# A change to a kernel

A Trainium2 kernel in raw Bass. Each change is traced through the code before it is run; then its result is given, and at the end why.

## The inputs

From the reference program:

~~~python
D_MODEL = 2048
BATCH = 1
SEQ = 512
DEPTH = 2
DEC_BATCH = 8
DEC_SEQ = 8
PAST_LEN = 2048
PAGE_SIZE = 128
N_MIXERS = 2
NORM_EPS = 1e-6
DA_HEAD_DIM = 128
DA_V_DIM = 2 * DA_HEAD_DIM
DA_HEADS = D_MODEL // DA_V_DIM
DA_QK_WIDTH = DA_HEADS * 2 * DA_HEAD_DIM
DA_WIDTH = DA_HEADS * DA_V_DIM
DA_LAYER_INDEX = 1
LAMBDA_INIT = 0.8 - 0.6 * math.exp(-0.3 * (DA_LAYER_INDEX - 1))
Q_BLOCK = 128
RET_HEADS = 8
RET_K_DIM = D_MODEL // RET_HEADS
RET_V_DIM = 2 * RET_K_DIM
RET_QK_WIDTH = RET_HEADS * RET_K_DIM
RET_WIDTH = RET_HEADS * RET_V_DIM
RET_CHUNK = 128
ROPE_BASE = 10000.0
kernel_name = 'hybrid_diffattn_retention_step'
_drawn_inputs = setup_inputs
def setup_inputs(seed: int = 0) -> dict:
    key = jax.random.key(seed)
    ks = jax.random.split(key, 20)
    f = jnp.float32
    n_pages = PAST_LEN // PAGE_SIZE
    n_used = DEC_BATCH * n_pages
    n_phys = n_used + (n_used + 3) // 4
    in_attn = 2 * DA_QK_WIDTH + 2 * DA_WIDTH
    in_ret = 2 * RET_QK_WIDTH + 2 * RET_WIDTH
    def gain(k, n):
        return 1.0 + 0.05 * jax.random.normal(k, (n,), f)
    page_table = jax.random.permutation(ks[5], n_phys)[:n_used].reshape(DEC_BATCH, n_pages).astype(jnp.int32)
    return {
        'x_prompt': jax.random.normal(ks[0], (BATCH, SEQ, D_MODEL), f),
        'x_sample': jax.random.normal(ks[1], (DEC_BATCH, DEC_SEQ, D_MODEL), f),
        'cache_k': jax.random.normal(ks[2], (n_phys, PAGE_SIZE, DA_HEADS, 2 * DA_HEAD_DIM), f),
        'cache_v': jax.random.normal(ks[3], (n_phys, PAGE_SIZE, DA_HEADS, DA_V_DIM), f),
        'page_table': page_table,
        'state_ret': 0.5 * jax.random.normal(ks[4], (DEC_BATCH, RET_HEADS, RET_K_DIM, RET_V_DIM), f),
        'norm_pre_attn': gain(ks[6], D_MODEL),
        'w_in_attn': jax.random.normal(ks[7], (D_MODEL, in_attn), f) * D_MODEL ** -0.5,
        'lambda_q1': 0.1 * jax.random.normal(ks[8], (DA_HEAD_DIM,), f),
        'lambda_k1': 0.1 * jax.random.normal(ks[9], (DA_HEAD_DIM,), f),
        'lambda_q2': 0.1 * jax.random.normal(ks[10], (DA_HEAD_DIM,), f),
        'lambda_k2': 0.1 * jax.random.normal(ks[11], (DA_HEAD_DIM,), f),
        'subln_w_attn': gain(ks[12], DA_V_DIM),
        'w_out_attn': jax.random.normal(ks[13], (DA_WIDTH, D_MODEL), f) * DA_WIDTH ** -0.5,
        'norm_post_attn': gain(ks[14], D_MODEL),
        'norm_pre_ret': gain(ks[15], D_MODEL),
        'w_in_ret': jax.random.normal(ks[16], (D_MODEL, in_ret), f) * D_MODEL ** -0.5,
        'w_out_ret': jax.random.normal(ks[17], (RET_WIDTH, D_MODEL), f) * RET_WIDTH ** -0.5,
        'norm_post_ret': gain(ks[18], D_MODEL),
    }
def setup_inputs(seed=0):
    import zlib
    import numpy as np
    out = dict(_drawn_inputs(seed))
    spreads = {}
    factors = {}
    for name, (base, spread) in spreads.items():
        noise = np.random.default_rng([zlib.crc32(name.encode()), seed]).standard_normal(out[name].shape)
        drawn = base * np.exp(spread * noise) if base else spread * noise
        out[name] = jnp.asarray(drawn.astype(out[name].dtype))
    for name, factor in factors.items():
        out[name] = (out[name] * factor).astype(out[name].dtype)
    return out
~~~

## The kernel

This version passes the check below. Parts that the changes do not touch are left out, as marked.

~~~python
import concourse.bass as bass
from concourse import mybir
from contextlib import ExitStack
import math
import numpy as np
D = 2048
SEQ = 512
NB, NQ = 8, 8
SMP = NB * NQ
T = SEQ + SMP
HALF = T // 2
PAST, PAGE = 2048, 128
# ... lines 13 to 17 left out
KT = D // 128
CH = 4
NCH = KT // CH
TILES = [(t, min(128, T - 128 * t)) for t in range(5)]
MASKED = -1e30
HC = 128 + 128 + 64 + 64 + 8 + 1 + 2
# ... lines 24 to 35 left out
    row = np.arange(SMP)
# ... lines 37 to 49 left out
    rope = np.concatenate([np.cos(ang), np.sin(ang)], 1)
# ... lines 51 to 68 left out
class Stage:
    def __init__(self, kind, /, **a):
        self.kind, self.a, self.upto = kind, a, {}
def adds(s):
# ... lines 73 to 80 stand in the diff
        i = a["i"]
        return {**({"w_used": 1} if i % 8 == 7 else {}), **({"proj0_full": 1} if i == 27 else {})}
    if k == "evacuate":
# ... lines 84 to 99 stand in the diff
        "scores": {"full4": 1, "full5": 1, "drained4": 1, "drained5": 1, "max_ready": 1, "exp_ready": 1, "p_ready": 1},
        "p_transpose": {"full7": 1, "drained7": 1},
        "pv": {"full7": 1, "drained7": 1, "o_var": 1, "o_rstd": 1, "o_normed": 1},
# ... lines 103 to 145 left out
def project_step(out, i0, w, cols, coef, kinds, inserts, n0, last, krow=0):
    for i in range(32):
        n = n0 * NCH + i // 8
        if i % 8 == 0 and n == 0:
            for m in (0, 1):
                out.append(Stage("load_w", slot=m, **i0(m)))
            out.append(Stage("split_w", slot=0))
            out.append(Stage("load_w", slot=0, **i0(2)))
        for s in inserts.get(i, []):
            out.append(s)
        out.append(Stage("project", i=i))
        if i % 8 == 2 and not (last and i // 8 == NCH - 1):
            out.append(Stage("split_w", slot=(n + 1) % 2))
            if i0(n + 3) is not None:
                out.append(Stage("load_w", slot=(n + 1) % 2, **i0(n + 3)))
        if i == 28:
            out.append(Stage("evacuate", cb=0, **kinds))
    for s in inserts.get(32, []):
        out.append(s)
    out.append(Stage("evacuate", cb=1, **kinds))
# ... lines 166 to 192 left out
def merge(*ds):
    out = {}
    for d in ds:
        for i, s in d.items():
            out.setdefault(i, []).extend(s)
    return out
def attention_pair(first, project, last=False):
# ... lines 200 to 210 left out
        return dict(w="in0", row=c * CH, cols=(s % 4) * D + (s // 4) * 256, coef=512)
    for s in range(8):
        hh, kind = divmod(s, 4)
        ins = {}
# ... lines 215 to 235 left out
    if project:
        out.append(Stage("carry"))
# ... lines 238 to 256 stand in the diff
    cols = [(0, 256), (D, 256), (2 * D, 512), (2 * D + 256, 512), (4 * D, 512), (4 * D + 256, 512)]
    cols[4], cols[5] = (2 * D + 2 * D, 512), (2 * D + 2 * D + 256, 512)
    def chunk(n):
# ... lines 260 to 262 left out
        return dict(w="in1", row=c * CH, cols=cols[s][0], coef=cols[s][1])
    for s in range(6):
        ins = {}
        if s in (3, 4):
# ... lines 267 to 280 stand in the diff
    for t in range(5):
        out.append(Stage("gate", t=t))
        out.append(Stage("store_ret", t=t))
# ... lines 284 to 293 stand in the diff
        return Segment([Stage("relay_area")] + stages)
# ... lines 295 to 315 left out
def hybrid_step_kernel(nc, x_prompt, x_sample, cache_k, cache_v, page_table, state_ret, norm_pre_attn, w_in_attn,
# ... lines 317 to 321 left out
    MUL, ADD, SUB, MAX = ALU.mult, ALU.add, ALU.subtract, ALU.max
    segs, sem_names = plan()
# ... lines 324 to 326 left out
    gated0_d = nc.dram_tensor("gated_attention", (D, T), f32, kind="Internal").ap()
    gated1_d = nc.dram_tensor("gated_retention", (2 * D, T), f32, kind="Internal").ap()
    x1_d = nc.dram_tensor("x_between_layers", (T, D), f32, kind="Internal").ap()
    weights = {"in0": w_in_attn, "in1": w_in_ret, "out0": w_out_attn, "out1": w_out_ret}
    weights = {k: v.rearrange("(k p) n -> p k n", p=128) for k, v in weights.items()}
    gated = {"out0": gated0_d.rearrange("(k p) t -> p k t", p=128), "out1": gated1_d.rearrange("(k p) t -> p k t", p=128)}
    ck = cache_k.rearrange("n s h d -> n s (h d)")
    cv = cache_v.rearrange("n s h d -> n s (h d)")
    xp, xs = x_prompt.rearrange("b s d -> (b s) d"), x_sample.rearrange("b s d -> (b s) d")
# ... lines 336 to 342 left out
    ctx = ExitStack()
    with ctx:
        def sb(name, shape, dt=f32):
            return ctx.enter_context(nc.sbuf_tensor(name, shape, dt))
        XH, XL = sb("XH", [128, KT, T], f32r), sb("XL", [128, KT, T], f32r)
        WR = sb("WR", [128, 2, CH, 256])
# ... lines 349 to 351 left out
        wpre = sb("wpre", [128, 2, KT])
# ... lines 353 to 359 left out
        used = [0]
        def lay(name, shape, dt=f32):
            n = int(np.prod(shape[1:]))
            lo = used[0]
            used[0] += n
            assert used[0] <= AREA, (name, used[0])
            a = area[0:shape[0], lo:lo + n]
            if dt is not f32:
                a = a.bitcast(dt)
            if len(shape) == 3:
                a = a.rearrange("p (a b) -> p a b", a=shape[1])
            if len(shape) == 4:
                a = a.rearrange("p (a b c) -> p a b c", a=shape[1], b=shape[2])
            return a
# ... lines 374 to 393 left out
        used[0] = 0
        rope, hc = lay("rope_sb", [128, 2 * T]), lay("hc", [128, HC])
# ... lines 396 to 399 left out
        qd, kd, sT = lay("qd", [128, 2, 128]), lay("kd", [128, 256]), lay("sT", [128, 128])
        qz, kz, gt = lay("qz", [128, 2, T]), lay("kz", [SMP, NB, 256]), lay("gt", [128, 2, 4 * 128])
# ... lines 402 to 410 stand in the diff
        wpost_in, wpost_free = ctx.enter_context(nc.semaphore("wpost_in")), ctx.enter_context(nc.semaphore("wpost_free"))
        rows_in = ctx.enter_context(nc.semaphore("rows_in"))
        rope_in = ctx.enter_context(nc.semaphore("rope_in"))
        setup_done = ctx.enter_context(nc.semaphore("setup_done"))
        lam_exp = ctx.enter_context(nc.semaphore("lam_exp"))
        lam_dot = ctx.enter_context(nc.semaphore("lam_dot"))
        starts_done = ctx.enter_context(nc.semaphore("starts_done"))
        sp_passed = ctx.enter_context(nc.semaphore("sp_passed"))
        pe_passed = ctx.enter_context(nc.semaphore("pe_passed"))
        chain_sem = {e: ctx.enter_context(nc.semaphore(f"{e}_order")) for e in ("dve", "act", "pool")}
# ... lines 421 to 434 left out
            def done(self, name):
                v = self.start[name] + self.stage.upto.get(name, 0)
                if name in self.seg.total and self.seg.times > 1:
                    v = self.i * self.seg.total[name] + v
                return v
            def before(self, name):
                return self.done(name) - self.own.get(name, 0)
# ... lines 442 to 454 left out
            def link(self, ins):
                self.n += 1
                ins.then_inc(self.sem, 1)
                v = self.start + self.n
                if self.seg is not None and self.seg.times > 1:
                    v = self.i * self.ROOM + v
                self.eng.wait_ge(self.sem, v)
        def run(eng, cnt, order, do):
            for seg in segs:
                def body(i):
                    cnt.enter(seg, i)
                    if order:
                        order.enter(seg, i)
                    for s in seg.stages:
                        f = do.get(s.kind)
                        if f:
                            cnt.at(s)
                            f(i + seg.first if seg.times > 1 else seg.first, **s.a)
                    if order:
                        order.leave()
                if seg.times > 1:
                    with eng.Fori(0, seg.times) as i:
                        body(i)
                else:
                    body(0)
                cnt.leave()
                if order:
                    order.left()
# ... lines 483 to 490 left out
                eng.nop().then_inc(sem[n], START[n])
# ... lines 492 to 498 stand in the diff
        block = ctx.enter_context(nc.Block())
        @block.sync
        def _(sp):
# ... lines 502 to 507 left out
            with nc.allow_non_contiguous_dma("small vectors, once"):
                for n, w in enumerate((norm_pre_attn, norm_pre_ret)):
                    sp.dma_start(wpre[:, n, :], w.rearrange("(k p) -> p k", p=128)).then_inc(const_in, 16)
                sp.dma_start(subln[:], subln_w_attn.rearrange("(e p) -> p e", p=128)).then_inc(const_in, 16)
            for n, v in enumerate((lambda_q1, lambda_k1, lambda_q2, lambda_k2)):
                sp.dma_start(njunk[:, n * 128:(n + 1) * 128], v.partition_broadcast(128)).then_inc(const_in, 16)
            sp.wait_ge(page_table_in, 16)
            def stand_apart():
                if c.seg.times > 1:
                    sp.sem_inc(sp_passed, 1)
            def load_w(g, slot, w, row, cols, coef):
                sp.wait_ge(sem["w_lo"], c.before("w_lo"))
# ... lines 520 to 532 stand in the diff
                    stand_apart()
                    page = sp.value_load(pt[0:1, b * PAGES + p:b * PAGES + p + 1], min_val=0, max_val=src.shape[0] - 1)
# ... lines 535 to 544 left out
            def row_tables(g):
# ... lines 546 to 560 left out
            def load_rope(g):
                sp.dma_start(rope[:], rope_d).then_inc(rope_in, 16)
            def load_state(g, b):
                for n in ("full6", "drained4", "drained5", "full5"):
                    sp.wait_ge(sem[n], c.before(n))
                    stand_apart()
# ... lines 567 to 590 stand in the diff
            begin(pe, PE_NAMES)
# ... lines 592 to 597 left out
            def tr(out, a, n=128):
                return nc.tensor.matmul(out, a, ident[0:n, 0:n], start=True, stop=True, is_transpose=True, skip_group_check=True)
            def project(g, i):
                chunk, cb, k = i // 8, (i // 4) % 2, i % 4
                slot, kt = chunk % 2, chunk * CH + k
                if i % 8 == 0:
                    pe.wait_ge(sem["w_lo"], c.before("w_lo"))
                if i == 0:
                    pe.wait_ge(sem["x_lo"], c.before("x_lo"))
# ... lines 607 to 679 left out
                pe.wait_ge(sem["e_rows"], c.before("e_rows"))
# ... lines 681 to 755 left out
            def rs_state(g, b):
# ... lines 757 to 764 left out
            def rs_out(g):
                pe.wait_ge(sem["full5"], c.before("full5"))
                pe.nop().then_inc(sem["full6"], 1)
            def gate(g, t):
# ... lines 769 to 772 left out
                pe.sem_inc(pe_passed, 1)
# ... lines 774 to 801 stand in the diff
            def copy(out, in_, scale=1.0):
                return nc.scalar.activation(out, in_, ACT.Copy, scale=scale)
# ... lines 804 to 808 left out
            def split_w(g, slot):
                act.wait_ge(sem[f"w_in{slot}"], c.before(f"w_in{slot}"))
# ... lines 811 to 820 stand in the diff
                act.wait_ge(sem[full], c.before(full))
                if kind == "+":
                    return
                f, extra = ACT.Copy, None
                if kind == "g":
                    act.wait_ge(sem["drained7"], c.before("drained7"))
                    act.wait_ge(sem["carried"], c.before("carried"))
                    dst, f, extra = sg[:, cb, :], ACT.Silu, sgN[:, hh * 2 + cb, :]
                elif kind == "gr":
                    for n in ("drained4", "drained5"):
                        act.wait_ge(sem[n], c.before(n))
                    dst, f = rsg[:, hh * 2 + cb, :], ACT.Silu
                elif kind in ("q", "k"):
# ... lines 834 to 837 left out
                    dst = (qT if kind == "q" else kT)[hh][:, cb, :]
# ... lines 839 to 865 left out
                        ins.then_inc(sem["exp_ready"], 1)
                        act.wait_ge(sem["exp_ready"], c.done("exp_ready"))
# ... lines 868 to 912 left out
                nc.scalar.activation(sN[:], sN[:], ACT.Exp, bias=ebias[:, 4:5], accum_out=lsum[:, 4:5]).then_inc(sem["e_rows"], 1)
                act.wait_ge(sem["e_rows"], c.done("e_rows"))
# ... lines 915 to 937 left out
            def rs_out(g):
# ... lines 939 to 941 left out
            def store_state_p(g):
# ... lines 943 to 945 left out
            def store_state(g, b):
# ... lines 947 to 950 left out
            def store_ret(g, t):
                n, R = 4 + t % 2, TILES[t][1]
# ... lines 953 to 996 stand in the diff
        @block.vector
        def _(dve):
            c, o = Count(), Order(dve, "dve")
            v = nc.vector
            def variance(ss, n):
                return v.tensor_scalar(ss, ss, 1.0 / n, EPS, MUL, ADD)
# ... lines 1003 to 1007 left out
            for n in range(2):
                o.link(v.tensor_tensor_reduce(out=njunk[:, 512:640], in0=njunk[:, n * 256:n * 256 + 128],
                                              in1=njunk[:, n * 256 + 128:n * 256 + 256], scale=1.0, scalar=0.0, op0=MUL, op1=ADD,
                                              accum_out=small[:, n:n + 1]))
# ... lines 1012 to 1015 left out
            v.tensor_scalar(subln[:], subln[:], 1.0 - LAMBDA_INIT, None, MUL).then_inc(setup_done, 1)
            dve.wait_ge(setup_done, 2)
            o.start = o.n
            def row_tables(g):
# ... lines 1020 to 1022 left out
                o.link(v.memset(qrow[:], 0.0))
            def split_w(g, slot):
# ... lines 1025 to 1034 stand in the diff
                    full = "w_used" if cb else "proj0_full"
                    dve.wait_ge(sem[full], c.before(full))
                    dst = yT[:, hh * 2 + cb, :]
                    o.link(v.tensor_tensor(dst[:, 0:HALF], bank[2 * cb][:, 0:HALF], dst[:, 0:HALF], ADD))
                    v.tensor_tensor(dst[:, HALF:T], bank[2 * cb + 1][:, 0:HALF], dst[:, HALF:T], ADD).then_inc(sem[f"proj{cb}_drained"], 1)
# ... lines 1040 to 1056 left out
                dve.wait_ge(sem["exp_ready"], c.done("exp_ready"))
# ... lines 1058 to 1076 left out
                dve.wait_ge(sem["proj0_drained"], c.before("proj0_drained"))
                dve.wait_ge(sem["proj1_drained"], c.before("proj1_drained"))
# ... lines 1079 to 1124 left out
                dve.wait_ge(sem["e_rows"], c.done("e_rows"))
# ... lines 1126 to 1154 left out
            def carry(g):
                for n in ("proj0_drained", "proj1_drained", "drained7", "full6", "full7"):
                    dve.wait_ge(sem[n], c.before(n))
                for hh in range(2):
                    o.link(v.tensor_copy(qS[:, 2 * hh:2 * hh + 2, :], qT[hh][:, :, SEQ:T]))
                    o.link(v.tensor_copy(kS[:, 2 * hh:2 * hh + 2, :], kT[hh][:, :, SEQ:T]))
# ... lines 1161 to 1166 stand in the diff
                dve.wait_ge(rope_in, 16)
                for n in ("full4", "full5"):
                    dve.wait_ge(sem[n], c.before(n))
                dst = (rqT, rkT)[which]
# ... lines 1171 to 1178 left out
            def ret_scores(g, c_):
# ... lines 1180 to 1204 left out
            def ret_norm(g, t):
                R = TILES[t][1]
# ... lines 1207 to 1209 left out
                variance(rst[0:R, 0:1], 512).then_inc(sem["o_var"], 1)
                dve.wait_ge(sem["o_var"], c.done("o_var"))
                dve.wait_ge(sem["o_rstd"], c.done("o_rstd"))
                v.tensor_scalar(oN[0:R, t, :], oN[0:R, t, :], rst[0:R, 1:2], None, MUL).then_inc(sem["o_normed"], 1)
                dve.wait_ge(sem["o_normed"], c.done("o_normed"))
            def rs_scores(g):
                dve.wait_ge(sem["full6"], c.before("full6"))
# ... lines 1217 to 1223 stand in the diff
                                           hc[:, 256:320].rearrange("p (b i) -> p b i", i=8), MUL))
                dve.wait_ge(sem["full5"], c.done("full5"))
# ... lines 1226 to 1233 left out
            def rs_state(g, b):
                dve.wait_ge(sem[f"state_out{b % 2}"], c.before(f"state_out{b % 2}"))
                for e in range(2):
                    dve.wait_ge(sem[f"full{4 + e}"], c.done(f"full{4 + e}"))
                    cols = slice(e * 512, (e + 1) * 512)
                    v.scalar_tensor_tensor(out=Sout[:, b % 2, cols], in0=Sin[:, b % 3, cols], scalar=hc[:, 394:395],
                                           in1=bank[4 + e][:, :], op0=MUL, op1=ADD).then_inc(sem[f"drained{4 + e}"], 1)
                    dve.wait_ge(sem[f"drained{4 + e}"], c.done(f"drained{4 + e}"))
            def gate(g, t):
                n, R = 4 + t % 2, TILES[t][1]
                for m in ("proj0_drained", "proj1_drained", f"gt_out{t % 2}"):
                    dve.wait_ge(sem[m], c.before(m))
                dve.wait_ge(sem[f"full{n}"], c.done(f"full{n}"))
                v.tensor_tensor(gt[:, t % 2, :].rearrange("p (k t) -> p k t", k=4)[:, :, 0:R],
# ... lines 1248 to 1289 stand in the diff
            begin(pool, POOL_NAMES)
# ... lines 1291 to 1294 left out
            def rsqrt(out, a, name, R=128, n=1):
                nc.gpsimd.tensor_tensor(out, a, power[0:R, 0:n], ALU.pow).then_inc(sem[name], 1)
            def pv(g, hp, qb, back):
                pool.wait_ge(sem["o_var"], c.done("o_var"))
                rsqrt(pst[:, 7:8], pst[:, 6:7], "o_rstd")
            def sample_end(g):
                pool.wait_ge(sem["drained7"], c.done("drained7"))
                rsqrt(rsS[:], rsS[:], "s_rstd", n=128)
            def ret_norm(g, t):
# ... lines 1304 to 1318 stand in the diff
_OUTS = [(1, SEQ, D), (NB, NQ, D), (1, SEQ, HEADS, 256), (1, SEQ, HEADS, 256), (1, HEADS, 256, 512),
         (NB, NQ, HEADS, 256), (NB, NQ, HEADS, 256), (NB, HEADS, 256, 512)]
def kernel(**inputs):
# ... lines 1322 to 1327 left out
    for name in _INS:
        a = _np.ascontiguousarray(inputs[name])
        arrays[f"in_{name}"] = a
        args.append(nc.dram_tensor(f"in_{name}", a.shape, _mybir.dt.from_np(a.dtype), kind="ExternalInput").ap())
    for i, shape in enumerate(_OUTS):
        args.append(nc.dram_tensor(f"out_{i}", shape, _mybir.dt.float32, kind="ExternalOutput").ap())
# ... lines 1334 to 1336 left out
~~~

## The check

Each version is built for the chip and then run in the instruction-level simulator with its race detector on. The run must end, and the outputs must be finite and agree with the reference within bounds. A version can fail by a data race, a semaphore race, a deadlock, NaN or inf, wrong values, a read of memory that it has not written, or a refusal by the build. The simulator fills memory that was never written with NaN and refuses most reads of bytes that still belong to an earlier tile.

## Change 1, to the kernel above

~~~diff
--- before.py
+++ after.py
@@ -73,8 +73,10 @@
     k, a = s.kind, s.a
     if k in ("relay_area", "load_rope", "row_tables"):
         return {}
-    if k == "load_w" or k == "load_g":
+    if k == "load_w":
         return {f"w_in{a['slot']}": 16}
+    if k == "load_g":
+        return {"gated_in": 16}
     if k == "split_w" or k == "split_g":
         return {"w_hi": 1, "w_lo": 1}
     if k == "project":
@@ -84,16 +86,13 @@
         return {f"proj{a['cb']}_drained": 1}
     if k == "rope":
         return {"rotated": 1}
-    if k == "norm_tile":
-        st = a["stage"]
-        out = {"x_in": 16}
-        if st:
-            out |= {"y_full": 1, "y_drained": 1, "y_var": 1, "y_rstd": 1, "x_sum": 1}
-        if st < 2:
-            out |= {"x_var": 1, "x_rstd": 1, "x_normed": 1, "xt_full": 1, "x_hi": 1, "x_lo": 1}
-        return out
+    if k == "y_tile":
+        return {f"x_in{a['t'] % 2}": 16, "y_full": 1, "y_sq": 1, "y_var": 1, "y_rstd": 1, "y_used": 1, "x_sum": 1}
+    if k == "x_tile":
+        return {**({} if a["stage"] else {f"x_in{a['t'] % 2}": 16}),
+                "x_sq": 1, "x_var": 1, "x_rstd": 1, "x_normed": 1, "xt_full": 1, "x_hi": 4, "x_lo": 1}
     if k == "store_x":
-        return {"x_out": 16}
+        return {f"x_out{a['t'] % 2}": 16}
     table = {
         "load_bias_prompt": {"bias_prompt_in": 16}, "load_bias_sample": {"bias_sample_in": 16},
         "load_head": {"head_in": 16},
@@ -238,19 +237,16 @@
     return out
 def outer_projection(w, krow, add):
     out = []
-    for k in range(2):
-        out.append(Stage("load_g", slot=k, layer=w, row=krow + k))
-    for k in range(KT):
-        out.append(Stage("split_g", slot=k % 2, kt=k))
-        if k + 2 < KT:
-            out.append(Stage("load_g", slot=k % 2, layer=w, row=krow + k + 2))
+    for k in range(0, KT, CH):
+        out.append(Stage("load_g", layer=w, row=krow + k, kt=k))
     def chunk(n):
         if n >= 8 * NCH:
             return None
         s, c = divmod(n, NCH)
         return dict(w=w, row=krow + c * CH, cols=s * 256, coef=0)
     for s in range(8):
-        project_step(out, chunk, w, 0, 0, dict(kind="+" if add else "y", hh=s), {}, s, s == 7)
+        project_step(out, chunk, w, 0, 0, dict(kind="+" if add else "y", hh=s),
+                     {8 * n: [Stage("split_g", kt=n * CH + k) for k in range(CH)] for n in range(NCH)} if s == 0 else {}, s, s == 7)
     return out
 def retention_head():
     out = [Stage("load_head")] + [Stage("load_state", b=b) for b in range(3)]
@@ -267,14 +263,14 @@
             ins = merge(ins, {2 + 2 * j: [Stage("natural", what="r", hh=s - 3, j=j)] for j in range(3)})
         if s == 4:
             for c in range(4):
-                ins = merge(ins, {8 + 6 * c: [Stage("ret_scores", c=c)], 10 + 6 * c: [Stage("ret_out", c=c)],
-                                  12 + 6 * c: [Stage("ret_state", c=c)], min(32, 14 + 6 * c): [Stage("ret_norm", t=c)]})
+                ins = merge(ins, {8 + 6 * c: [Stage("ret_scores", c=c)], 11 + 6 * c: [Stage("ret_out", c=c)],
+                                  12 + 6 * c: [Stage("ret_state", c=c)], 13 + 6 * c: [Stage("ret_norm", t=c)]})
         if s == 5:
-            ins = merge(ins, {0: [Stage("store_state_p"), Stage("rs_scores")], 3: [Stage("rs_intra")]})
+            ins = merge(ins, {0: [Stage("store_state_p"), Stage("rs_scores")], 7: [Stage("rs_intra")]})
             for b in range(NB):
-                ins = merge(ins, {4 + 3 * b: [Stage("rs_state", b=b)],
-                                  6 + 3 * b: [Stage("store_state", b=b)] + ([Stage("load_state", b=b + 3)] if b + 3 < NB else [])})
-            ins = merge(ins, {27: [Stage("rs_out")], 28: [Stage("ret_norm", t=4)]})
+                ins = merge(ins, {8 + 5 * b // 2: [Stage("rs_state", b=b)],
+                                  10 + 5 * b // 2: [Stage("store_state", b=b)] + ([Stage("load_state", b=b + 3)] if b + 3 < NB else [])})
+            ins = merge(ins, {28: [Stage("rs_out")], 29: [Stage("ret_norm", t=4)]})
         project_step(out, chunk, "in1", 0, 0, dict(kind=["q", "k", "v", "v", "g", "g"][s] + "r", hh=s % 2), ins, s, s == 5)
         if s < 2:
             out.append(Stage("rope", which=s))
@@ -284,10 +280,13 @@
     return out
 def norm_segment(stage):
     out = []
-    for t in range(5):
-        out.append(Stage("norm_tile", t=t, stage=stage))
-        if stage:
-            out.append(Stage("store_x", t=t, stage=stage))
+    for t in range(6):
+        if stage and t < 5:
+            out.append(Stage("y_tile", t=t, stage=stage))
+        if stage and t:
+            out.append(Stage("store_x", t=t - 1, stage=stage))
+        if stage < 2 and t:
+            out.append(Stage("x_tile", t=t - 1, stage=stage))
     return out
 def plan():
     def relaid(stages):
@@ -402,9 +401,12 @@
         rjunk, rst = lay("rjunk", [128, 512]), lay("rst", [128, 4])
         used[0] = 0
         yT = lay("yT", [128, KT, T])
-        xt, yn, njunk, wpost = lay("xt", [128, D]), lay("yn", [128, D]), lay("njunk", [128, D]), lay("wpost", [128, D])
-        nst = lay("nst", [128, 8])
-        bank = [ctx.enter_context(nc.psum_tensor(f"bank{i}", [128, 512], f32)) for i in range(8)]
+        gstage = lay("gstage", [128, KT, T])
+        used[0] = KT * T
+        xt, yn, njunk, wpost = lay("xt", [128, 2, D]), lay("yn", [128, 2, D]), lay("njunk", [128, D]), lay("wpost", [128, D])
+        nst = lay("nst", [128, 2, 4])
+        low, high = [ctx.enter_context(nc.psum_tensor(n, [128, 4, 512], f32)) for n in ("low_banks", "high_banks")]
+        bank = [(low, high)[i // 4][:, i % 4, :] for i in range(8)]
         sem = {n: ctx.enter_context(nc.semaphore(n)) for n in sem_names}
         const_in = ctx.enter_context(nc.semaphore("const_in"))
         page_table_in = ctx.enter_context(nc.semaphore("page_table_in"))
@@ -492,7 +494,7 @@
         PE_NAMES = [n for n in sem_names if n.startswith("full") or n in
                     ("w_used", "proj0_full", "y_full", "xt_full", "pv_done")]
         SP_NAMES = [n for n in sem_names if "_in" in n]
-        ACT_NAMES = [n for n in sem_names if "_out" in n] + ["w_hi", "exp_ready", "e_rows", "y_drained", "x_normed", "x_hi",
+        ACT_NAMES = [n for n in sem_names if "_out" in n] + ["w_hi", "exp_ready", "e_rows", "y_sq", "x_sq", "x_normed", "x_hi",
                                                             "proj0_drained", "proj1_drained"]
         POOL_NAMES = ["o_rstd", "s_rstd", "y_rstd", "x_rstd"]
         DVE_NAMES = [n for n in sem_names if n not in PE_NAMES + SP_NAMES + ACT_NAMES + POOL_NAMES]
@@ -520,13 +522,11 @@
                 stand_apart()
                 col = bass.ds(g * coef + cols, 256) if coef else slice(cols, cols + 256)
                 sp.dma_start(WR[:, slot, :, :], weights[w][:, row:row + CH, col]).then_inc(sem[f"w_in{slot}"], 16)
-            def load_g(g, slot, layer, row):
-                sp.wait_ge(sem["w_lo"], c.before("w_lo"))
+            def load_g(g, layer, row, kt):
                 for n in ("gated_out", "gs_out") if layer == "out0" else ("gt_out0", "gt_out1"):
                     sp.wait_ge(sem[n], c.before(n))
-                stand_apart()
-                sp.dma_start(WR[:, slot, :, :].rearrange("p a b -> p (a b)")[:, 0:T], gated[layer][:, row, :]
-                             ).then_inc(sem[f"w_in{slot}"], 16)
+                sp.wait_ge(sem["w_lo"], c.before("w_lo"))
+                sp.dma_start(gstage[:, kt:kt + CH, :], gated[layer][:, row:row + CH, :]).then_inc(sem["gated_in"], 16)
             def load_cache(src, ring, name, freed):
                 def f(g, b, p):
                     sp.wait_ge(sem[freed(p)], c.before(freed(p)))
@@ -567,24 +567,28 @@
                 sp.dma_start(Sin[:, b % 3, :].rearrange("p (e v) -> p e v", e=2),
                              st_in[bass.ds(g + b * HEADS, 1), :, :, :].rearrange("a p e v -> p (a e) v")
                              ).then_inc(sem[f"state_in{b % 3}"], 16)
-            def norm_tile(g, t, stage):
+            def load_x(t, src):
                 R = TILES[t][1]
-                if stage and t == 0:
-                    sp.wait_ge(sem["proj1_drained"], c.before("proj1_drained"))
-                    stand_apart()
+                sp.dma_start(xt[0:R, t % 2, :], src if src is not None else (xp[t * 128:t * 128 + R, :] if t < 4 else xs)
+                             ).then_inc(sem[f"x_in{t % 2}"], 16)
+            def y_tile(g, t, stage):
+                R = TILES[t][1]
+                if t == 0:
+                    for n in ("proj1_drained", "x_sum", "w_lo"):
+                        sp.wait_ge(sem[n], c.before(n))
                     sp.dma_start(wpost[:], (norm_post_attn, norm_post_ret)[stage - 1].partition_broadcast(128)).then_inc(wpost_in, 16)
-                if stage < 2:
-                    sp.wait_ge(sem["x_hi"], c.before("x_hi"))
-                    sp.wait_ge(sem["x_lo"], c.before("x_lo"))
-                sp.wait_ge(sem["x_out"], c.before("x_out"))
-                if stage == 0:
-                    sp.wait_ge(sem["x_normed"], c.before("x_normed"))
-                src = x1_d[t * 128:t * 128 + R, :] if stage == 2 else (xp[t * 128:t * 128 + R, :] if t < 4 else xs)
-                sp.dma_start(xt[0:R, :], src).then_inc(sem["x_in"], 16)
+                sp.wait_ge(sem[f"x_out{t % 2}"], c.before(f"x_out{t % 2}"))
+                sp.wait_ge(sem["x_normed"], c.before("x_normed"))
+                load_x(t, x1_d[t * 128:t * 128 + R, :] if stage == 2 else None)
+            def x_tile(g, t, stage):
+                if not stage:
+                    if t > 1:
+                        sp.wait_ge(sem["x_normed"], c.before("x_normed") - 1)
+                    load_x(t, None)
             run(sp, c, None, dict(relay_area=all_done(sp, c), load_w=load_w, load_g=load_g, load_k=load_cache(ck, Kr, "k", lambda p: f"full{4 + p % 2}"),
                                   load_v=load_cache(cv, Vr, "v", lambda p: "pv_done"), load_bias_sample=load_bias_sample,
                                   load_bias_prompt=load_bias_prompt, load_head=load_head, load_state=load_state,
-                                  norm_tile=norm_tile, load_rope=load_rope, row_tables=row_tables))
+                                  y_tile=y_tile, x_tile=x_tile, load_rope=load_rope, row_tables=row_tables))
         @block.tensor
         def _(pe):
             c = Count()
@@ -774,28 +778,26 @@
                 for j in range(4):
                     last = tr(bank[n][:, j * 128:j * 128 + R], oN[0:R, t, j * 128:(j + 1) * 128], R)
                 last.then_inc(sem[f"full{n}"], 1)
-            def norm_tile(g, t, stage):
+            def y_tile(g, t, stage):
                 R = TILES[t][1]
-                if stage:
-                    for n in ("proj0_drained", "proj1_drained", "x_lo", "y_drained"):
-                        pe.wait_ge(sem[n], c.before(n))
-                    for j in range(KT):
-                        last = tr(bank[j // 4][0:R, (j % 4) * 128:(j % 4) * 128 + 128], yT[:, j, t * 128:t * 128 + R])
-                    last.then_inc(sem["y_full"], 1)
-                if stage < 2:
-                    pe.wait_ge(sem["x_normed"], c.done("x_normed"))
-                    if stage:
-                        pe.wait_ge(sem["y_drained"], c.done("y_drained"))
-                    pe.wait_ge(sem["x_lo"], c.before("x_lo"))
-                    for j in range(KT):
-                        last = tr(bank[j // 4][:, (j % 4) * 128:(j % 4) * 128 + R], yn[0:R, j * 128:(j + 1) * 128], R)
-                    last.then_inc(sem["xt_full"], 1)
+                for n in ("proj0_drained", "proj1_drained", "y_used"):
+                    pe.wait_ge(sem[n], c.before(n))
+                for j in range(KT):
+                    last = tr(bank[j // 4][0:R, (j % 4) * 128:(j % 4) * 128 + 128], yT[:, j, t * 128:t * 128 + R])
+                last.then_inc(sem["y_full"], 1)
+            def x_tile(g, t, stage):
+                R = TILES[t][1]
+                pe.wait_ge(sem["x_normed"], c.done("x_normed"))
+                pe.wait_ge(sem["x_lo"], c.before("x_lo"))
+                for j in range(KT):
+                    last = tr(bank[4 + j // 4][:, (j % 4) * 128:(j % 4) * 128 + R], yn[0:R, t % 2, j * 128:(j + 1) * 128], R)
+                last.then_inc(sem["xt_full"], 1)
             run(pe, c, None, dict(project=project, scores=scores, p_transpose=p_transpose, pv=pv, o_transpose=o_transpose,
                                   natural=natural, page=page, qk=qk, soft_new=soft_new, e_transpose=e_transpose, mix=mix, value=value, value_new=value_new, sample_end=sample_end,
                                   ret_scores=lambda g, c: ret_scores(g, c),
                                   ret_out=lambda g, c: (ret_out if c else ret_out0)(g, c),
                                   ret_state=lambda g, c: ret_state(g, c), rs_scores=rs_scores, rs_intra=rs_intra,
-                                  rs_state=rs_state, rs_out=rs_out, gate=gate, norm_tile=norm_tile))
+                                  rs_state=rs_state, rs_out=rs_out, gate=gate, y_tile=y_tile, x_tile=x_tile))
         @block.scalar
         def _(act):
             c, o = Count(), Order(act, "act")
@@ -811,10 +813,10 @@
                 act.wait_ge(sem["w_used"], c.before("w_used"))
                 copy(WH[:, slot, :, :], WR[:, slot, :, :]).then_inc(sem["w_hi"], 1)
                 act.wait_ge(sem["w_hi"], c.done("w_hi"))
-            def split_g(g, slot, kt):
-                act.wait_ge(sem[f"w_in{slot}"], c.before(f"w_in{slot}"))
+            def split_g(g, kt):
+                act.wait_ge(sem["gated_in"], c.before("gated_in"))
                 act.wait_ge(sem["w_used"], c.before("w_used"))
-                copy(XH[:, kt, :], WR[:, slot, :, :].rearrange("p a b -> p (a b)")[:, 0:T]).then_inc(sem["w_hi"], 1)
+                copy(XH[:, kt, :], gstage[:, kt, :]).then_inc(sem["w_hi"], 1)
                 act.wait_ge(sem["w_hi"], c.done("w_hi"))
             def evacuate(g, cb, kind, hh):
                 full = "w_used" if cb else "proj0_full"
@@ -953,44 +955,42 @@
                 act.wait_ge(sem[f"drained{n}"], c.before(f"drained{n}"))
                 act.dma_start(gated1_d[bass.ds(g * 512, 512), t * 128:t * 128 + R].rearrange("(k p) t -> p k t", p=128),
                               gt[:, t % 2, :].rearrange("p (k t) -> p k t", k=4)[:, :, 0:R]).then_inc(sem[f"gt_out{t % 2}"], 16)
-            def norm_tile(g, t, stage):
+            def y_tile(g, t, stage):
+                R = TILES[t][1]
+                act.wait_ge(sem["y_full"], c.done("y_full"))
+                nc.scalar.activation(njunk[0:R, :], low[0:R, :, :].rearrange("p a b -> p (a b)"), ACT.Square,
+                                     accum_out=nst[0:R, t % 2, 0:1]).then_inc(sem["y_sq"], 1)
+                act.wait_ge(sem["y_sq"], c.done("y_sq"))
+            def x_tile(g, t, stage):
                 R = TILES[t][1]
                 if stage:
-                    act.wait_ge(sem["y_full"], c.done("y_full"))
-                    act.wait_ge(sem["x_out"], c.before("x_out"))
-                    act.wait_ge(sem["xt_full"], c.before("xt_full"))
-                    for j in range(4):
-                        ins = copy(yn[0:R, j * 512:(j + 1) * 512], bank[j][0:R, :])
-                        if j == 3:
-                            ins.then_inc(sem["y_drained"], 1)
-                            act.wait_ge(sem["y_drained"], c.done("y_drained"))
-                        else:
-                            o.link(ins)
-                if stage < 2:
-                    act.wait_ge(sem["x_rstd"], c.done("x_rstd"))
-                    act.wait_ge(sem["xt_full"], c.before("xt_full"))
-                    copy(yn[0:R, :], xt[0:R, :], scale=nst[0:R, 3:4]).then_inc(sem["x_normed"], 1)
-                    act.wait_ge(sem["x_normed"], c.done("x_normed"))
-                    act.wait_ge(sem["xt_full"], c.done("xt_full"))
-                    for j in range(KT):
-                        ins = copy(XH[:, j, t * 128:t * 128 + R], bank[j // 4][:, (j % 4) * 128:(j % 4) * 128 + R],
-                                   scale=wpre[:, stage, j:j + 1])
-                        if j == KT - 1:
-                            ins.then_inc(sem["x_hi"], 1)
-                            act.wait_ge(sem["x_hi"], c.done("x_hi"))
-                        else:
-                            o.link(ins)
+                    act.wait_ge(sem["x_sum"], c.before("x_sum"))
+                else:
+                    act.wait_ge(sem[f"x_in{t % 2}"], c.done(f"x_in{t % 2}"))
+                nc.scalar.activation(njunk[0:R, :], xt[0:R, t % 2, :], ACT.Square, accum_out=nst[0:R, t % 2, 2:3]
+                                     ).then_inc(sem["x_sq"], 1)
+                act.wait_ge(sem["x_rstd"], c.done("x_rstd"))
+                act.wait_ge(sem["xt_full"], c.before("xt_full"))
+                copy(yn[0:R, t % 2, :], xt[0:R, t % 2, :], scale=nst[0:R, t % 2, 3:4]).then_inc(sem["x_normed"], 1)
+                act.wait_ge(sem["x_normed"], c.done("x_normed"))
+                act.wait_ge(sem["xt_full"], c.done("xt_full"))
+                for j in range(KT):
+                    ins = copy(XH[:, j, t * 128:t * 128 + R], bank[4 + j // 4][:, (j % 4) * 128:(j % 4) * 128 + R],
+                               scale=wpre[:, stage, j:j + 1])
+                    if j % 4 == 3:
+                        ins.then_inc(sem["x_hi"], 1)
+                act.wait_ge(sem["x_hi"], c.done("x_hi"))
             def store_x(g, t, stage):
                 R = TILES[t][1]
-                act.wait_ge(sem["x_sum"], c.before("x_sum"))
+                act.wait_ge(sem["x_sum"], c.before("x_sum") - (1 if t < 4 else 0))
                 dst = x1_d[t * 128:t * 128 + R, :] if stage == 1 else (yp[t * 128:t * 128 + R, :] if t < 4 else ys)
-                act.dma_start(dst, xt[0:R, :]).then_inc(sem["x_out"], 16)
+                act.dma_start(dst, xt[0:R, t % 2, :]).then_inc(sem[f"x_out{t % 2}"], 16)
             run(act, c, o, dict(relay_area=all_done(act, c), split_w=split_w, split_g=split_g, evacuate=evacuate, scores=scores, p_transpose=p_transpose,
                                 natural=natural, store_natural=store_natural, store_gated=store_gated, page=page,
                                 soft_exp=soft_exp, e_transpose=e_transpose, value_new=value_new, store_sample=store_sample,
                                 ret_scores=lambda g, c: ret_scores(g, c), ret_out=lambda g, c: ret_out(g, c),
                                 rs_out=rs_out, store_state_p=store_state_p, store_state=store_state, store_ret=store_ret,
-                                norm_tile=norm_tile, store_x=store_x))
+                                y_tile=y_tile, x_tile=x_tile, store_x=store_x))
             for n in sem_names:
                 if "_out" in n:
                     act.wait_ge(sem[n], c.start[n])
@@ -1025,10 +1025,9 @@
                 dve.wait_ge(sem["w_hi"], c.done("w_hi"))
                 v.tensor_tensor(WL[:, slot, :, :], WR[:, slot, :, :], WH[:, slot, :, :].bitcast(f32), SUB).then_inc(sem["w_lo"], 1)
                 dve.wait_ge(sem["w_lo"], c.done("w_lo"))
-            def split_g(g, slot, kt):
+            def split_g(g, kt):
                 dve.wait_ge(sem["w_hi"], c.done("w_hi"))
-                v.tensor_tensor(XL[:, kt, :], WR[:, slot, :, :].rearrange("p a b -> p (a b)")[:, 0:T],
-                                XH[:, kt, :].bitcast(f32), SUB).then_inc(sem["w_lo"], 1)
+                v.tensor_tensor(XL[:, kt, :], gstage[:, kt, :], XH[:, kt, :].bitcast(f32), SUB).then_inc(sem["w_lo"], 1)
                 dve.wait_ge(sem["w_lo"], c.done("w_lo"))
             def evacuate(g, cb, kind, hh):
                 if kind == "+":
@@ -1161,6 +1160,8 @@
                     o.link(v.tensor_copy(vS[0:SMP, hh * 256:hh * 256 + 256], vn[hh][0:SMP, 4, :]))
                 v.tensor_copy(sgS[:], sgN[:]).then_inc(sem["carried"], 1)
                 dve.wait_ge(sem["carried"], c.done("carried"))
+            def load_rope(g):
+                o.link(v.memset(qz[:], 0.0))
             def rope_(g, which):
                 for n in ("proj0_drained", "proj1_drained"):
                     dve.wait_ge(sem[n], c.before(n))
@@ -1217,7 +1218,6 @@
                 dve.wait_ge(sem["full4"], c.done("full4"))
                 v.tensor_tensor(sT[0:SMP, 0:SMP], bank[4][0:SMP, 0:SMP], hc[0:SMP, 320:384], MUL).then_inc(sem["drained4"], 1)
                 dve.wait_ge(sem["drained4"], c.done("drained4"))
-                o.link(v.memset(qz[:], 0.0))
                 for e in range(2):
                     o.link(v.tensor_tensor(qz[:, e, :].rearrange("p (b r) -> p b r", r=72)[:, :, 0:8],
                                            rqT[:, e, SEQ:T].rearrange("p (b i) -> p b i", i=8),
@@ -1248,42 +1248,36 @@
                                 bank[n][:, :].rearrange("p (k t) -> p k t", k=4)[:, :, 0:R],
                                 rsg[:, :, t * 128:t * 128 + R], MUL).then_inc(sem[f"drained{n}"], 1)
                 dve.wait_ge(sem[f"drained{n}"], c.done(f"drained{n}"))
-            def norm_tile(g, t, stage):
+            def y_tile(g, t, stage):
                 R = TILES[t][1]
-                if stage:
-                    dve.wait_ge(sem["y_drained"], c.done("y_drained"))
-                    o.link(v.tensor_tensor_reduce(out=njunk[0:R, :], in0=yn[0:R, :], in1=yn[0:R, :], scale=1.0, scalar=0.0,
-                                                  op0=MUL, op1=ADD, accum_out=nst[0:R, 0:1]))
-                    variance(nst[0:R, 0:1], D).then_inc(sem["y_var"], 1)
-                    dve.wait_ge(sem["y_var"], c.done("y_var"))
-                    dve.wait_ge(wpost_in, 16 * stage)
-                    dve.wait_ge(sem["y_rstd"], c.done("y_rstd"))
-                    o.link(v.scalar_tensor_tensor(out=yn[0:R, :], in0=yn[0:R, :], scalar=nst[0:R, 1:2], in1=wpost[0:R, :],
-                                                  op0=MUL, op1=MUL))
-                dve.wait_ge(sem["x_in"], c.done("x_in"))
-                if stage:
-                    v.tensor_tensor(xt[0:R, :], xt[0:R, :], yn[0:R, :], ADD).then_inc(sem["x_sum"], 1)
-                    dve.wait_ge(sem["x_sum"], c.done("x_sum"))
-                if stage < 2:
-                    o.link(v.tensor_tensor_reduce(out=njunk[0:R, :], in0=xt[0:R, :], in1=xt[0:R, :], scale=1.0, scalar=0.0,
-                                                  op0=MUL, op1=ADD, accum_out=nst[0:R, 2:3]))
-                    variance(nst[0:R, 2:3], D).then_inc(sem["x_var"], 1)
-                    dve.wait_ge(sem["x_var"], c.done("x_var"))
-                    dve.wait_ge(sem["x_hi"], c.done("x_hi"))
-                    for j in range(KT):
-                        xc = slice(t * 128, t * 128 + R)
-                        ins = v.scalar_tensor_tensor(out=XL[:, j, xc], in0=bank[j // 4][:, (j % 4) * 128:(j % 4) * 128 + R],
-                                                     scalar=wpre[:, stage, j:j + 1], in1=XH[:, j, xc].bitcast(f32), op0=MUL, op1=SUB)
-                        if j == KT - 1:
-                            ins.then_inc(sem["x_lo"], 1)
-                            dve.wait_ge(sem["x_lo"], c.done("x_lo"))
-                        else:
-                            o.link(ins)
+                n, xv, yv = nst[0:R, t % 2, :], xt[0:R, t % 2, :], yn[0:R, t % 2, :]
+                dve.wait_ge(sem["y_sq"], c.done("y_sq"))
+                variance(n[:, 0:1], D).then_inc(sem["y_var"], 1)
+                dve.wait_ge(wpost_in, 16 * stage)
+                dve.wait_ge(sem["y_rstd"], c.done("y_rstd"))
+                v.scalar_tensor_tensor(out=yv, in0=low[0:R, :, :].rearrange("p a b -> p (a b)"), scalar=n[:, 1:2],
+                                       in1=wpost[0:R, :], op0=MUL, op1=MUL).then_inc(sem["y_used"], 1)
+                dve.wait_ge(sem["y_used"], c.done("y_used"))
+                dve.wait_ge(sem[f"x_in{t % 2}"], c.done(f"x_in{t % 2}"))
+                v.tensor_tensor(xv, xv, yv, ADD).then_inc(sem["x_sum"], 1)
+                dve.wait_ge(sem["x_sum"], c.done("x_sum"))
+            def x_tile(g, t, stage):
+                R = TILES[t][1]
+                dve.wait_ge(sem["x_sq"], c.done("x_sq"))
+                variance(nst[0:R, t % 2, 2:3], D).then_inc(sem["x_var"], 1)
+                for j in range(KT):
+                    if j % 4 == 0:
+                        dve.wait_ge(sem["x_hi"], c.done("x_hi") - 3 + j // 4)
+                    xc = slice(t * 128, t * 128 + R)
+                    last = v.scalar_tensor_tensor(out=XL[:, j, xc], in0=bank[4 + j // 4][:, (j % 4) * 128:(j % 4) * 128 + R],
+                                                  scalar=wpre[:, stage, j:j + 1], in1=XH[:, j, xc].bitcast(f32), op0=MUL, op1=SUB)
+                last.then_inc(sem["x_lo"], 1)
+                dve.wait_ge(sem["x_lo"], c.done("x_lo"))
             run(dve, c, o, dict(row_tables=row_tables, relay_area=all_done(dve, c), split_w=split_w, split_g=split_g, evacuate=evacuate, scores=scores, pv=pv, o_transpose=o_transpose,
                                 page=page, place_q=place_q, qk=qk, soft_new=soft_new, soft_exp=soft_exp,
-                                e_transpose=e_transpose, mix=mix, sample_end=sample_end, carry=carry, rope=rope_,
+                                e_transpose=e_transpose, mix=mix, sample_end=sample_end, carry=carry, rope=rope_, load_rope=load_rope,
                                 ret_scores=lambda g, c: ret_scores(g, c), ret_state=lambda g, c: ret_state(g, c),
-                                ret_norm=ret_norm, rs_scores=rs_scores, rs_state=rs_state, gate=gate, norm_tile=norm_tile))
+                                ret_norm=ret_norm, rs_scores=rs_scores, rs_state=rs_state, gate=gate, y_tile=y_tile, x_tile=x_tile))
         @block.gpsimd
         def _(pool):
             c = Count()
@@ -1304,15 +1298,15 @@
                 R = TILES[t][1]
                 pool.wait_ge(sem["o_var"], c.done("o_var"))
                 rsqrt(rst[0:R, 1:2], rst[0:R, 0:1], "o_rstd", R)
-            def norm_tile(g, t, stage):
+            def y_tile(g, t, stage):
                 R = TILES[t][1]
-                if stage:
-                    pool.wait_ge(sem["y_var"], c.done("y_var"))
-                    rsqrt(nst[0:R, 1:2], nst[0:R, 0:1], "y_rstd", R)
-                if stage < 2:
-                    pool.wait_ge(sem["x_var"], c.done("x_var"))
-                    rsqrt(nst[0:R, 3:4], nst[0:R, 2:3], "x_rstd", R)
-            run(pool, c, None, dict(pv=pv, sample_end=sample_end, ret_norm=ret_norm, norm_tile=norm_tile))
+                pool.wait_ge(sem["y_var"], c.done("y_var"))
+                rsqrt(nst[0:R, t % 2, 1:2], nst[0:R, t % 2, 0:1], "y_rstd", R)
+            def x_tile(g, t, stage):
+                R = TILES[t][1]
+                pool.wait_ge(sem["x_var"], c.done("x_var"))
+                rsqrt(nst[0:R, t % 2, 3:4], nst[0:R, t % 2, 2:3], "x_rstd", R)
+            run(pool, c, None, dict(pv=pv, sample_end=sample_end, ret_norm=ret_norm, y_tile=y_tile, x_tile=x_tile))
 _INS = ["x_prompt", "x_sample", "cache_k", "cache_v", "page_table", "state_ret", "norm_pre_attn", "w_in_attn",
         "lambda_q1", "lambda_k1", "lambda_q2", "lambda_k2", "subln_w_attn", "w_out_attn", "norm_post_attn",
         "norm_pre_ret", "w_in_ret", "w_out_ret", "norm_post_ret"]
~~~

### Trace

1. Diff in order.
   - `adds`: new counts `gated_in`, `y_sq`, `y_used`, `x_sq`, `x_in0/1`, `x_out0/1`; `x_hi` is 4 per tile.
   - `outer_projection`: four `load_g`, with `split_g` inserted at i=0, 8, 16, 24 of s=0.
   - `retention_head`: insert positions move.
   - `norm_segment`: split into `y_tile`, `store_x`, `x_tile`, skewed by one tile.
   - Layout: `gstage`; two-slot `xt`, `yn`, `nst`; `low`/`high` PSUM tensors.
   - `ACT_NAMES`, then handlers on all five engines.
   - The `qz` memset moves from `rs_scores` to `load_rope`.

2. Space. KT*T = 16*576 = 9216 floats. `yT` is 0..9216 and `gstage` 9216..18432. Then `used[0] = KT * T` puts `xt` at 9216..13312, `yn` to 17408, `njunk` to 19456, `wpost` to 21504 and `nst` to 21512. `AREA` and the other big layouts are left out, so the total cannot be formed. The assert in `lay` remains a risk that no printed line settles.

3. `gstage` lies under `xt`, `yn` and half of `njunk`. Can the norm overwrite bytes still being split? SP at `y_tile` t=0 waits for `proj1_drained`, `x_sum`, `w_lo`; `w_lo` follows each DVE read of `gstage`, and DVE's wait on `w_hi` follows ACT's read. DVE writes `yn` after its own splits. ACT writes `njunk` after `y_full`, which PE issues after projections that waited for `w_lo`. All three are ordered. In the other direction, `load_g` waits for `w_lo` before the second half's refill, and the `relay_area` handlers on SP, ACT and DVE guard relaid segments. The `plan` lines placing them are left out.

4. Four DMAs share `gated_in`. Can a wait pass on a mixture? At the first `split_g` all four stages are already counted, so `c.before` is the start value plus 64, which requires every increment of all four. The next batch (if any) comes after `w_lo`, hence after those ACT waits passed. This meets the DMA page's warning about partial counts.

5. Split timing. At i=8 the inserts split kt 4..7 before `project` 8; PE's `i % 8 == 0` wait on `w_lo` counts them. At i=24 the same holds for kt 12..15. ACT's `w_used` wait needs only the chunk that PE ended at i=7, 15 or 23, so there is no cycle. Old `XH` readers belong to earlier projections, covered by that wait. Shapes agree: `[128, 4, 576]` both sides.

6. Removed `stand_apart` acts only with `c.seg.times > 1`. The rows and columns in these stages are Python constants and these segments appear to run once; the segment list is left out.

7. Retention positions. For c=0..3: scores 8, 14, 20, 26; out 11, 17, 23, 29; state 12, 18, 24, 30; norm 13, 19, 25, 31. The order among these four is as before. For c=3, out now follows the cb=0 evacuation, whose `drained4`/`drained5` waits count only earlier stages, so nothing later is needed. For s=5, `rs_state` is at 8, 10, 13, 15, 18, 20, 23, 25 and `store_state` at 10, 12, 15, 17, 20, 22, 25, 27. At key 10, b=0's store and load of state 3 are appended before b=1's `rs_state`; at 15, b=2's store precedes b=3. `load_state` 3 at 10 precedes its use at 15. `rs_out` 28 follows the last store.

8. `qz` zeroed once. `rs_scores` fills eight columns of every 72, the same places for every head, so the zeros between survive if no layout overlays them inside the loop. Rope shares the retention layout and overlaps `yT`, so `load_rope` has to follow the norm. The memset is linked, and the later writes keep their `full6` and `full4` waits, which separate them from PE's reads of the preceding head.

9. Stage order with y: y0; y1, store0, x0; y2, store1, x1; y3, store2, x2; y4, store3, x3; store4, x4. Slot reuse at y2: SP waits for `x_out0` (store0) and `x_normed` (x0), so `xt` slot 0 is free. `yn` slot 0 at y2: DVE has passed x0, which waited for `x_hi`, hence for `xt_full`, so PE has read it. ACT's write of `yn` in x0 waits for `x_sum` through y1, so DVE's add of y0 is done.

10. `store_x` waits for `c.before("x_sum") - 1`: store0 follows y1, count 2-1 = 1, right; store4 has no later y, so it subtracts 0 and waits for 5. Stage 2 loads `x1_d` by parity after the matching `x_out`, so the DRAM read is ordered.

11. Stage 0: x0 and x1 load at once; x2 waits for `x_normed` 2-1 = 1, meaning x0 released slot 0; x4 waits for 3. ACT's Square writes `njunk`, where the lambdas were set up. Can it overtake DVE's dot products? ACT's setup lines are left out; `lam_dot` and `lam_exp` exist for that exchange, but its printed line cannot be quoted.

12. PSUM. y transposes write banks 0..3; ACT squares them, DVE reads after `y_rstd`, itself behind `y_sq`; PE's next y waits for `y_used`. x transposes use 4..7; PE waits for `x_lo`. ACT signals `x_hi` at j=3, 7, 11, 15. DVE waits for `done - 3 + j // 4`, i.e. +1, +2, +3, +4, so it reads bank 4 only after ACT left it. The PSUM page's bank rule is met.

13. The links between the ACT copies are gone. Does j=3's increment cover j=0..2? The outputs are disjoint, and the Trainium skill's PSUM page calls ScalarE and VectorE queues strict FIFO, with increments firing on completion. No copy reads its neighbour's output. DVE's sixteen XL writes are likewise disjoint.

14. `nst` columns: ACT's accumulator is read by DVE after `y_sq`/`x_sq`, Pool follows `*_var`, and consumers follow `*_rstd`. `njunk` rewrites on ACT are separated by waits on `y_sq` or `x_rstd`.

15. Operands: ACT Square and DVE `scalar_tensor_tensor` read `[R, 2048]` across four banks; the advanced page allows multi-bank reads, and DVE takes one PSUM tensor. Each transpose stays within a bank. Pool touches SBUF alone.

16. Deadlock hunt, middle tile: y3's PE needs `y_used`(2), its load needs `x_normed`(1); ACT issued x1 before y3's Square. x2 then needs `x_sum`(3), which DVE reaches after `y_sq`(3), already issued. The chain moves.

17. After stages 0 and 1, PE reuses the high banks behind `project`'s `x_lo` wait at i=0; that wait also implies the last `y_used` after stage 1. Attention's inserts before it are left out.

18. Weighing: no printed line gives a failure. The riskiest access is the load into `xt` over `gstage`, closed by SP's `w_lo` wait at t=0; the residue is the unseen `AREA`, setup and plan. The forecast is a pass.

Verdict before the run: it passes the check (chance of passing: 77 in 100).

### Result

The version passed the check.

## Why change 1 passed

A near version failed with a semaphore race:

~~~text
SemaphoreRace: Activation (I-24890) waits for semaphore $161 x_in >= 32, which can be met by SP (I-86) (incremented it to 32) and also by SP (I-87) (incremented it to 48): on hardware the wait may pass after either.
~~~

From that version to this one:

~~~diff
--- before.py
+++ after.py
@@ -88,10 +88,10 @@
         return {"rotated": 1}
     if k == "y_tile":
-        return {"x_in": 16, "y_full": 1, "y_sq": 1, "y_var": 1, "y_rstd": 1, "y_used": 1, "x_sum": 1}
+        return {f"x_in{a['t'] % 2}": 16, "y_full": 1, "y_sq": 1, "y_var": 1, "y_rstd": 1, "y_used": 1, "x_sum": 1}
     if k == "x_tile":
-        return {**({} if a["stage"] else {"x_in": 16}),
+        return {**({} if a["stage"] else {f"x_in{a['t'] % 2}": 16}),
                 "x_sq": 1, "x_var": 1, "x_rstd": 1, "x_normed": 1, "xt_full": 1, "x_hi": 4, "x_lo": 1}
     if k == "store_x":
-        return {"x_out": 16}
+        return {f"x_out{a['t'] % 2}": 16}
     table = {
         "load_bias_prompt": {"bias_prompt_in": 16}, "load_bias_sample": {"bias_sample_in": 16},
@@ -571,5 +571,5 @@
                 R = TILES[t][1]
                 sp.dma_start(xt[0:R, t % 2, :], src if src is not None else (xp[t * 128:t * 128 + R, :] if t < 4 else xs)
-                             ).then_inc(sem["x_in"], 16)
+                             ).then_inc(sem[f"x_in{t % 2}"], 16)
             def y_tile(g, t, stage):
                 R = TILES[t][1]
@@ -578,5 +578,5 @@
                         sp.wait_ge(sem[n], c.before(n))
                     sp.dma_start(wpost[:], (norm_post_attn, norm_post_ret)[stage - 1].partition_broadcast(128)).then_inc(wpost_in, 16)
-                sp.wait_ge(sem["x_out"], c.before("x_out"))
+                sp.wait_ge(sem[f"x_out{t % 2}"], c.before(f"x_out{t % 2}"))
                 sp.wait_ge(sem["x_normed"], c.before("x_normed"))
                 load_x(t, x1_d[t * 128:t * 128 + R, :] if stage == 2 else None)
@@ -967,5 +967,5 @@
                     act.wait_ge(sem["x_sum"], c.before("x_sum"))
                 else:
-                    act.wait_ge(sem["x_in"], c.done("x_in"))
+                    act.wait_ge(sem[f"x_in{t % 2}"], c.done(f"x_in{t % 2}"))
                 nc.scalar.activation(njunk[0:R, :], xt[0:R, t % 2, :], ACT.Square, accum_out=nst[0:R, t % 2, 2:3]
                                      ).then_inc(sem["x_sq"], 1)
@@ -985,5 +985,5 @@
                 act.wait_ge(sem["x_sum"], c.before("x_sum") - (1 if t < 4 else 0))
                 dst = x1_d[t * 128:t * 128 + R, :] if stage == 1 else (yp[t * 128:t * 128 + R, :] if t < 4 else ys)
-                act.dma_start(dst, xt[0:R, t % 2, :]).then_inc(sem["x_out"], 16)
+                act.dma_start(dst, xt[0:R, t % 2, :]).then_inc(sem[f"x_out{t % 2}"], 16)
             run(act, c, o, dict(relay_area=all_done(act, c), split_w=split_w, split_g=split_g, evacuate=evacuate, scores=scores, p_transpose=p_transpose,
                                 natural=natural, store_natural=store_natural, store_gated=store_gated, page=page,
@@ -1259,5 +1259,5 @@
                                        in1=wpost[0:R, :], op0=MUL, op1=MUL).then_inc(sem["y_used"], 1)
                 dve.wait_ge(sem["y_used"], c.done("y_used"))
-                dve.wait_ge(sem["x_in"], c.done("x_in"))
+                dve.wait_ge(sem[f"x_in{t % 2}"], c.done(f"x_in{t % 2}"))
                 v.tensor_tensor(xv, xv, yv, ADD).then_inc(sem["x_sum"], 1)
                 dve.wait_ge(sem["x_sum"], c.done("x_sum"))
~~~

The place most easily broken is the skewed, two-slot load of `xt`: two input DMAs can now be in flight at once. In stage 0, `x_tile` on SP waits for `x_normed` only `if t > 1`, so the loads of t=0 and t=1 go out together.

The near version counted both on one `x_in`. Its message shows ACT waiting for `x_in >= 32` while SP's increments to 32 and to 48 can both meet it. The waiting line there is `act.wait_ge(sem["x_in"], c.done("x_in"))`; the tile is t=0, with t=1's load also in flight, since that load does not wait for `x_normed`.

This version uses `sem[f"x_in{t % 2}"]`. Loads on one semaphore are then two tiles apart, and `c.before("x_normed") - 1` holds the load of t until tile t-2 was normalised, which on ACT follows its wait for that tile's load. In the y stages the load of t waits for `x_out` of its own slot, whose store follows `x_sum` of t-2, hence DVE's wait on that load.

The ground is in the DMA page and the case in the message: a DMA's +16 comes from engines finishing independently, so one semaphore per in-flight slot where a wait counts only some of the loads in flight that nothing orders (unlike `gated_in`, whose wait requires every increment of all four). `x_out` is split alike; no run shows it alone.

On a chip. No chip run of this version is shown, and a pass in the simulator leaves that open.

The trace in hindsight. Steps 9 to 11 came nearest to the deciding point: they traced slot reuse by parity, with `x_normed` 2-1 = 1 for t=2 and 3 for t=4, but as a question of overwritten bytes. None asked whether two loads in flight could meet one `x_in` wait, though step 4 asked exactly that of `gated_in`. So the decisive risk was closed only in part.

The pass settles, for the simulator, the doubts about `AREA` (step 2), the plan and `relay_area` (3), the segment list (6), the lambda setup under `njunk` (11) and attention's inserts (17), all resting on left-out lines.

To carry over. When a change double-buffers a DMA target, check that each in-flight slot has its own completion semaphore and that the next load on that semaphore is held until the previous load's wait has passed or the increments that this wait counts have all arrived.
